# A change to a kernel

A Trainium2 kernel in raw Bass. Each change is traced through the code before it is run; then its result is given, and at the end why.

## The inputs

From the reference program:

~~~python
D_MODEL = 2048
BATCH = 1
SEQ = 256
DEPTH = 1
D_MIX = D_MODEL
C_CONV = D_MIX // 2
HEAD_DIM = 64
N_HEADS = (D_MIX - C_CONV) // HEAD_DIM
N_KV = 2
GROUP = N_HEADS // N_KV
ATTN_W = N_HEADS * HEAD_DIM
KV_W = N_KV * HEAD_DIM
CONV_WIDTH = 31
WINDOW = 128
BLOCK = 128
LN_EPS = 1e-5
NEG_INF = -1e30
DEEPNORM_ALPHA = (2 * DEPTH) ** 0.25
DEEPNORM_BETA = (8 * DEPTH) ** -0.25
SPLIT_SIZES = (C_CONV, C_CONV, C_CONV, ATTN_W, KV_W, KV_W, ATTN_W)
D_IN = sum(SPLIT_SIZES)
SPLIT_POINTS = tuple(int(p) for p in np.cumsum(SPLIT_SIZES)[:-1])
MEM_LEN = 256
EPS = 1e-6
NEG = -1e30
BIG = 1e30
NSA_HEADS = 8
NSA_KV_HEADS = 2
NSA_GROUP = NSA_HEADS // NSA_KV_HEADS
NSA_DK = 128
NSA_DV = 128
CMP_LEN = 32
CMP_STRIDE = 16
CMP_HIDDEN = 256
SEL_BLOCK = 64
SEL_TOP = 16
WINDOW_2 = 512
NSA_QBLOCK = 64
GLA_HEADS = 4
GLA_DK = 128
GLA_DV = 256
GLA_GATE_RANK = 16
GLA_GATE_NORM = 16.0
GLA_CHUNK = 64
D_MIX_2 = NSA_HEADS * NSA_DV + GLA_HEADS * GLA_DV
MEM_HEADS = 4
MEM_DH = 128
def setup_inputs(seed=0):
    out = dict(first_inputs(seed))
    for name, value in second_inputs(seed + 1).items():
        if name != "x":
            out[name + "_2"] = value
    return out
def setup_inputs(seed=0):
    import zlib
    import numpy as np
    out = dict(_drawn_inputs(seed))
    spreads = {}
    factors = {'b_in': 7.48,
     'conv_b': 6.968,
     'conv_ln_g': 2.712,
     'conv_ln_b': 8.0,
     'sinks': 8.0,
     'g_q_2': 2.92,
     'g_kc_2': 7.798,
     'g_ks_2': 5.559,
     'g_kw_2': 5.297,
     'b_gk_2': 3.714,
     'g_gla_out_2': 3.132,
     'g_cross_2': 8.0,
     'g_mem_2': 8.0,
     'g_cq_2': 8.0,
     'g_ck_2': 8.0,
     'g_ffn_2': 8.0}
    for name, (base, spread) in spreads.items():
        noise = np.random.default_rng([zlib.crc32(name.encode()), seed]).standard_normal(out[name].shape)
        drawn = base * np.exp(spread * noise) if base else spread * noise
        out[name] = jnp.asarray(drawn.astype(out[name].dtype))
    for name, factor in factors.items():
        out[name] = (out[name] * factor).astype(out[name].dtype)
    return out
~~~

## The kernel

This version passes the check below. Parts that the changes do not touch are left out, as marked.

~~~python
from contextlib import ExitStack
import concourse.bass as bass
from concourse import mybir
P = 128
ALU = mybir.AluOpType
ACT = mybir.ActivationFunctionType
F32 = mybir.dt.float32
F32R = mybir.dt.float32r
I32 = mybir.dt.int32
U8 = mybir.dt.uint8
AX_X = mybir.AxisListType.X
T = 256
TT = T // P
D = 2048
KT = D // P
NG = 512
STEP = 2
CHUNK = 4
# ... lines 19 to 22 left out
TAPS = 31
HEADS = 16
HD = 64
# ... lines 26 to 30 left out
QH = 8
DK = 128
NCMP = (T - 32) // 16 + 1
# ... lines 34 to 36 left out
MH = 4
# ... lines 38 to 43 left out
def stack_kernel(nc, a, out):
# ... lines 45 to 55 left out
    for name, col, n in (("cm0", 0, 512), ("cm1", T, 512),
                         ("q0", 3 * C, 512), ("q1", 3 * C + 512, 512), ("kv", 4 * C, 256),
                         ("cm2", 2 * T, 512), ("cm3", 3 * T, 512),
                         ("ag0", 4 * C + 256, 512), ("ag1", 4 * C + 768, 512),
                         ("ga0", 2 * C, 512), ("ga1", 2 * C + 512, 512)):
# ... lines 61 to 81 left out
    G = {g["name"]: g for g in groups}
# ... lines 83 to 96 left out
    for g in groups:
        for c in range(g["kt"] // CHUNK):
# ... lines 99 to 101 left out
            src = g["w"].rearrange("(k p) n -> p k n", p=P)[:, k:k + CHUNK, g["col"]:g["col"] + g["n"]]
            chunks.append(dict(src=src, n=g["n"], k=CHUNK, step=g["s0"] + 2 * c, group=g))
            if g["name"].startswith("cm"):
# ... lines 105 to 107 left out
            for i, (name, j) in enumerate(compress_after):
                if g["s0"] + STEP * c == G[name]["s0"] + j // STEP * STEP + 4:
                    chunks.append(dict(src=compress_src[i], n=256, k=8, step=None, group=None, direct=i))
# ... lines 111 to 117 left out
    with ExitStack() as ctx:
        def sem(name):
            return ctx.enter_context(nc.semaphore(name))
# ... lines 121 to 145 left out
        cols = const("cols", [P, 197])
        idle_root = const("idle_root", [P, 8])
        convw = const("convw", [P, 8, 32])
        sinks = const("sinks", [P, HEADS])
        bias = const("bias", [P, 2, NG])
# ... lines 151 to 161 left out
        ps_g = [[ctx.enter_context(nc.psum_tensor(f"ps_g{p}{t}", [P, NG], F32)) for t in range(TT)]
                for p in range(2)]
        ps_m = [ctx.enter_context(nc.psum_tensor(f"ps_m{i}", [P, NG], F32)) for i in range(4)]
# ... lines 165 to 203 left out
        def evacuated(e, g, later=None):
            e.wait_ge(s_free[pair_of(g)], TT * (g["turn"] + 1) + plus(later, TT))
        def psum_ready(e, g, later=None):
            e.wait_ge(s_used, g["s0"] + g["ns"] + plus_steps(later))
# ... lines 208 to 220 left out
        def build_pe(pe, name, src, before=None, only=None, later=None):
            u0, n = builds[name]
            turn = UNITS_GU if name.startswith("gu") else 4
            for u in (range(n) if only is None else only):
# ... lines 225 to 230 left out
                for k in range(2):
                    for t in range(TT):
                        last = pe.transpose(build_bank(name, u)[:, (2 * k + t) * P:(2 * k + t + 1) * P],
                                            src(2 * u + k, t), ident[:])
                last.then_inc(s_xt, 1)
        def build_act(act, name, dst, gain=None, before=None, only=None, later=None, offset=None):
            u0, n = builds[name]
            for u in (range(n) if only is None else only):
# ... lines 239 to 241 left out
                bank = build_bank(name, u)
                if gain is None:
                    act.copy(dst(2 * u, 2).rearrange("p k t -> p (k t)"), bank[:]).then_inc(s_xh, 1)
                else:
                    for k in range(2):
                        dst_k, src_k = dst(2 * u + k, 1).rearrange("p k t -> p (k t)"), bank[:, k * T:(k + 1) * T]
                        if offset is None:
                            last = act.activation(dst_k, src_k, ACT.Copy, scale=gain(2 * u + k))
                        else:
                            last = act.activation(dst_k, src_k, ACT.Identity, scale=gain(2 * u + k),
                                                  bias=offset(2 * u + k))
                    last.then_inc(s_xh, 1)
        def build_dve(dve, name, dst_hi, dst_lo, gain=None, only=None, later=None):
            u0, n = builds[name]
            for u in (range(n) if only is None else only):
                dve.wait_ge(s_xh, u0 + u + 1 + plus(later, UNITS_GU))
                bank = build_bank(name, u)
                if gain is None:
                    dve.tensor_tensor(dst_lo(2 * u, 2).rearrange("p k t -> p (k t)"), bank[:],
                                      dst_hi(2 * u, 2).rearrange("p k t -> p (k t)").bitcast(F32),
                                      ALU.subtract).then_inc(s_xl, 1)
                else:
                    for k in range(2):
                        last = dve.scalar_tensor_tensor(
                            out=dst_lo(2 * u + k, 1).rearrange("p k t -> p (k t)"), in0=bank[:, k * T:(k + 1) * T],
# ... lines 267 to 279 left out
        def gemm(pe, g, j, opH, opL, before=None, later=None, used=1, each=None):
# ... lines 281 to 321 left out
        def gemm_T(pe, g, j, before=None):
# ... lines 323 to 328 left out
            for k in range(STEP):
# ... lines 330 to 337 left out
                for ct in range(n // P):
                    wh = step_view(hi, s)[:, k * n + ct * P:k * n + (ct + 1) * P]
                    wl = step_view(lo, s)[:, k * n + ct * P:k * n + (ct + 1) * P]
                    dst = ps_g[pair_of(g)][ct // 2][:, (ct % 2) * T:(ct % 2 + 1) * T]
                    pe.matmul(dst, wh, aH[:, kk, :], start=first and ct % 2 == 0, stop=False)
                    pe.matmul(dst, wh, aL[:, kk, :], start=False, stop=False)
                    last = pe.matmul(dst, wl, aH[:, kk, :], start=False, stop=final and ct % 2 == 1)
# ... lines 345 to 372 left out
        bias_groups = ["kv", "ag0", "ag1", "wo0", "wo1", "wo2", "wo3"]
        bias_used = sem("output_bias_added")
        def bias_slot(e, name):
            i = bias_groups.index(name)
            e.wait_ge(s_bias[i % 2], 16 * (i // 2 + 1))
            return bias[:, i % 2, :G[name]["n"]]
# ... lines 379 to 381 left out
        hT = put("hT", 136, [P, 8, T + TAPS - 1])
        cT = put("cT", 145.25, [P, 8, T])
        stg = put("stg", 153.25, [P, TT, NG])
        kT = put("kT", 157.25, [P, KVH, T])
        v_sb = put("v_sb", 159.25, [P, TT, P])
# ... lines 387 to 390 left out
        k_dup = put("k_dup", 163.25, [P, TT, KVH, 2, HD])
# ... lines 392 to 399 left out
        sq_sb = put("sq_sb", 136, [P, 8, T])
        yaH = put("yaH", 120, [P, 8, T], F32R)
        yaL = put("yaL", 181.75, [P, 8, T], F32R)
        param_rows = put("param_rows", 112, [P, P])
        pe_rows = put("pe_rows", 112.5, [96, P])
        cw_rows = put("cw_rows", 113, [TAPS, C])
        CB, CLG, CLB, GM, GC, GME, GF, BGK, GQ, GKC, GKS, GKW, GCQ, GCK = (
            0, 8, 16, 24, 40, 56, 72, 88, 92, 93, 94, 95, 96, 97)
        GNS, GGL = 98, 99
        PEK, PEV, BCV, BCG, BGA, BQ = 101, 133, 165, 173, 181, 189
        row_loads = [("conv_b", CB, 8), ("conv_ln_g", CLG, 8), ("conv_ln_b", CLB, 8), ("g_mix_2", GM, 16),
                     ("g_cross_2", GC, 16), ("g_mem_2", GME, 16), ("g_ffn_2", GF, 16), ("b_gk_2", BGK, 4),
                     ("g_q_2", GQ, 1), ("g_kc_2", GKC, 1), ("g_ks_2", GKS, 1), ("g_kw_2", GKW, 1),
                     ("g_cq_2", GCQ, 1), ("g_ck_2", GCK, 1), ("g_nsa_out_2", GNS, 1), ("g_gla_out_2", GGL, 2)]
        N_PAR = 16 * (len(row_loads) + 3 + 1 + 1 + 1)
        s_cols = sem("param_columns_in_psum")
        s_colsb = sem("param_columns_ready")
# ... lines 417 to 422 stand in the diff
        s_sm = sem("scores_shifted")
        s_exp = sem("exp_done")
        s_pb = sem("probs_blocks_transposed")
        s_pw = sem("probs_blocks_stored")
        s_pr = sem("probs_T_loaded")
        s_pv = sem("pv_done")
        s_yn = sem("pv_normalized")
        s_yat = sem("attn_gated")
        s_lns = sem("conv_ln_sums")
        s_lnw = sem("conv_ln_weights_ready")
        s_lnp = sem("conv_ln_parts_copied")
        s_lnd = sem("conv_centered")
        s_lnq = sem("conv_squared")
        s_lnv = sem("conv_variance_ready")
        s_lnt = sem("conv_ln_root_ready")
        s_lnx = sem("conv_normalized")
        s_lny = sem("conv_through_silu")
# ... lines 440 to 477 left out
        off_bias = small_at["bias"]
# ... lines 479 to 581 left out
        s_gE = sem("level_exponents")
        s_gX = sem("level_decays")
        s_gQ = sem("level_operands")
        s_gP = sem("level_products")
        s_gS = sem("level_scores_taken")
        s_gB = sem("blocks_of_32_placed")
        s_go = sem("gla_out")
        s_goc = sem("gla_out_copied")
        s_y2n = sem("nsa_rows_ready")
        s_y2g = sem("gla_rows_ready")
        s_rl = sem("gla_gate_ready")
        s_mem = sem("mem_landed")
        s_kept = sem("memory_operand_stored")
        s_kkept = sem("memory_keys_stored")
        s_back = sem("memory_operand_and_keys_back")
        kept_hi = nc.dram_tensor("kept_hi", (P, KT, T), F32R, kind="Internal").ap()
        kept_lo = nc.dram_tensor("kept_lo", (P, KT, T), F32R, kind="Internal").ap()
# ... lines 599 to 605 stand in the diff
            def load(c, src=None, later=None):
                ch = chunks[c]
                if c >= NRAW:
                    old = chunks[c - NRAW]
                    if old["step"] is None:
                        sp.wait_ge(s_direct, old["direct"] + 1)
                    else:
                        sp.wait_ge(s_lo, old["step"] + 2 + plus_steps(later))
                dst = raw[:, c % NRAW, :ch["k"] * ch["n"]].rearrange("p (k n) -> p k n", k=ch["k"])
                if "halves" in ch:
                    for ks, landed in (((0, 1), s_first[0]), ((1, STEP), s_first[1]), ((STEP, CHUNK), s_raw[0])
                                       ) if c == 0 else (((0, CHUNK), s_raw[c % NRAW]),):
                        for h in range(2):
                            sp.dma_start(dst[:, slice(*ks), h * T:(h + 1) * T], ch["halves"][h][:, slice(*ks), :]
                                         ).then_inc(landed, 16)
                else:
                    sp.dma_start(dst, ch["src"] if src is None else src).then_inc(s_raw[c % NRAW], 16)
            for c, ch in enumerate(chunks[:G["fg0"]["c0"]]):
# ... lines 624 to 636 left out
                if g is not None and g["name"] in bias_groups and c == g["c0"]:
                    i = bias_groups.index(g["name"])
                    if 2 <= i < 5:
                        evacuated(sp, G[bias_groups[i - 2]])
# ... lines 641 to 643 left out
                    sp.dma_start(bias[:, i % 2, :g["n"]], b[g["col"]:g["col"] + g["n"]].partition_broadcast(P)
# ... lines 645 to 669 left out
            for j in range(3):
                evacuated(sp, G[f"fd1{j}"])
# ... lines 672 to 683 left out
        def _(pool):
# ... lines 685 to 701 left out
            def layer_two_constants():
# ... lines 703 to 715 left out
                own(pool.tensor_scalar(distc[:], distc[:], 15.5, 1.0, ALU.add, ALU.mult))
# ... lines 717 to 733 left out
            pool.memset(hT[:, :, 0:TAPS - 1], 0.0).then_inc(s_pad, 1)
# ... lines 735 to 753 left out
            evacuated(pool, G["mk"])
# ... lines 755 to 761 left out
            pool.wait_ge(s_xl, built("y2", KT))
            pool.dma_start(ckn[:].rearrange("p t h d -> p t (h d)"), kept_keys).then_inc(s_back, 16)
            pool.wait_ge(s_back, 16)
            pool.dma_start(mH[:], kept_hi).then_inc(s_back, 16)
            pool.dma_start(mL[:], kept_lo).then_inc(s_back, 16)
            for i in range(FF // NG):
                pool.wait_ge(s_hb, i + 1)
                for q in range(4):
                    for t in range(TT):
                        pool.dma_start(turned[:, :, :, t, q, :].rearrange("b r k c -> r k b c"),
                                       hb[32 * q:32 * q + 32, t, :].rearrange("r (k b c) -> r k b c", k=4, b=4)
                                       ).then_inc(s_hw, 16)
                pool.wait_ge(s_hw, 16 * 4 * TT * (i + 1))
                pool.dma_start(hnT[:].rearrange("p k t -> p (k t)"), turned.rearrange("b r k t a c -> (b r) (k t a c)")
                               ).then_inc(s_hr, 16)
        WINDOW_CONSTS = 7
        POOL_CONSTS = 19
        after_kv = G["kv"]["s0"] + 8
# ... lines 780 to 786 stand in the diff
        gla_units = {("w2o1first", 1): (4, 5), ("w2o1first", 2): (6,), ("w2o1first", 3): (7,)}
        y2_units = {3: (0,), 4: (1,), 6: (2, 3)}
        @block.tensor
        def _(pe):
            pe.wait_ge(s_pool, 2)
            def x_T(us):
                build_pe(pe, "x", lambda k, t: x[:, t, k * P:(k + 1) * P],
                         lambda u: pe.wait_ge(s_x[u // 2], 16), only=us)
            x_T([0, 1])
            def param_columns():
                pe.wait_ge(s_par, N_PAR)
                pe.wait_ge(s_xl, built("x", KT))
                pe.transpose(ps_m[2][:, 0:NCOL], param_rows[0:NCOL, :], ident[0:NCOL, 0:NCOL])
                pe.transpose(ps_m[2][:, NCOL:197], pe_rows[:, :], ident[0:96, 0:96]).then_inc(s_cols, 1)
                for c in range(8):
                    last = pe.transpose(ps_m[3][:, 32 * c:32 * c + TAPS], cw_rows[:, c * P:(c + 1) * P],
                                        ident[0:TAPS, 0:TAPS])
                last.then_inc(s_cols, 1)
            def k_T():
                evacuated(pe, G["kv"])
                pe.wait_ge(s_colsb, 2)
                for h in range(KVH):
                    for t in range(TT):
                        last = pe.transpose(ps_m[2][:, h * T + t * P:h * T + (t + 1) * P],
                                            k_dup[:, t, h].rearrange("p a b -> p (a b)"), ident[:])
                last.then_inc(s_qt, 1)
            def scores(u):
                if u == 0:
                    evacuated(pe, G["q0"])
                    evacuated(pe, G["q1"])
                    pe.wait_ge(s_qT, 1)
                if u >= 1:
                    pe.wait_ge(s_sm, u)
                k = u // (HEADS // KVH // 2)
                for h in range(2):
                    r = h * HD
                    pe.matmul(ps_m[h][:, 0:P], qT[r:r + HD, u, 0:P], kT[r:r + HD, k, 0:P], start=True, stop=True)
                for h in range(2):
                    r = h * HD
                    last = pe.matmul(ps_m[h][:, P:3 * P], qT[r:r + HD, u, P:T], kT[r:r + HD, k, :],
                                     start=True, stop=True)
# ... lines 828 to 842 stand in the diff
                    scores(pair_slot[p])
                for h in range(2):
                    if p - PV - h in pair_slot:
                        pv(pair_slot[p - PV - h], h)
            def channel_parts(i, src):
                if i == 0:
                    pe.wait_ge(s_pool, WINDOW_CONSTS)
                    pe.wait_ge(s_xl, built("yattn", 8))
                    pe.wait_ge(s_conv, conv_units)
                else:
                    pe.wait_ge(s_lnp, 1)
                    pe.wait_ge(s_lnq, 2)
                for c in range(8):
                    q = 32 * (c % 4)
                    last = pe.matmul(ps_m[1][q:q + 32, 0:T], ones[:, 0:32], src[:, c, :], start=(c < 4), stop=(c >= 4),
                                     tile_position=(0, q))
                last.then_inc(s_lns, 1)
            def channel_mean(i):
# ... lines 861 to 869 left out
            for g in groups[:11]:
                for j in range(g["ns"]):
                    p = g["s0"] + j
                    if g["name"] in ("kv", "ag0", "ag1"):
# ... lines 874 to 883 left out
                    if p - 1 in GATE:
                        h = GATE.index(p - 1)
                        build_pe(pe, "yattn", lambda k, t: q_sb[:, t, k * P:(k + 1) * P], before_y,
                                 only=range(2 * h, 2 * h + 2))
                    if p == LN:
                        channel_parts(0, cT)
# ... lines 890 to 919 left out
            def unit_begin(ready=None):
                if t2[0] >= 1:
                    pe.wait_ge(s_t2c, t2[0])
                if isinstance(ready, str):
                    evacuated(pe, G[ready])
# ... lines 925 to 1034 left out
            def level_products(i):
                bank = ps_m[2 + i % 2]
# ... lines 1037 to 1045 left out
                if i <= SMALL:
                    for h in range(TT):
                        for g_ in range(GH):
                            for q in range(4):
# ... lines 1050 to 1055 left out
                                last = pe.matmul(bank[32 * q:32 * q + 32, o:o + 32], l_, r_, start=True, stop=True,
                                                 tile_position=(0, 32 * q))
                elif i < 8:
                    L = 2 ** (i - 1)
                    for h in range(TT):
                        for g_ in range(GH):
                            for b in range(0, P, 2 * L):
                                at = g_ * T + h * P + b
                                o = (h * GH + g_) * L
                                last = pe.matmul(bank[b:b + L, o:o + L], ops[:, at:at + L], ops[:, at + L:at + 2 * L],
                                                 start=True, stop=True, tile_position=(0, b))
                else:
                    for g_ in range(GH):
                        last = pe.matmul(bank[:, g_ * P:(g_ + 1) * P], ops[:, g_ * T:g_ * T + P],
# ... lines 1070 to 1162 left out
            def hq_T(u):
                evacuated(pe, G[f"w2o{u // 2}"])
                build_pe(pe, "hq", lambda k, t: x[:, t, k * P:(k + 1) * P], only=[u])
            def cross_T(buf, h, rows=None):
# ... lines 1167 to 1169 left out
                else:
                    evacuated(pe, G[rows])
# ... lines 1172 to 1203 left out
            def pv3(u):
# ... lines 1205 to 1207 left out
                if u == 2:
                    evacuated(pe, G["mv"])
# ... lines 1210 to 1249 left out
            def hf_T(us):
                build_pe(pe, "hf", lambda k, t: x[:, t, k * P:(k + 1) * P],
                         lambda u: evacuated(pe, G[f"co{u // 2}"]), only=us)
# ... lines 1253 to 1290 left out
                        last.then_inc(s_used, 1)
                if t == 0:
                    last.then_inc(s_last, 1)
        @block.scalar
        def _(act):
            for s in range(2):
                build_act(act, "x", A(aH), only=[s])
                split_hi(act, s)
            def silu_gate(j):
                evacuated(act, G[f"ag{j}"])
                act.activation(stg[:], stg[:], ACT.Silu).then_inc(s_stga, 1)
            def conv_gate(j):
                g = G[f"cm{j}"]
                psum_ready(act, g)
                act.wait_ge(s_colsb, 1)
                if j >= 2:
                    evacuated(act, G[f"cm{j - 2}"])
                for c in range(2):
# ... lines 1309 to 1314 stand in the diff
                for ct in range(4):
                    last = act.activation(dst(ct), ps_g[pair_of(g)][ct // 2][:, (ct % 2) * T:(ct % 2 + 1) * T], func,
                                          bias=cols[:, b + ct:b + ct + 1])
                    if ct % 2:
                        last.then_inc(s_free[pair_of(g)], 1)
            def k_T():
                act.wait_ge(s_qt, 1)
                act.copy(kT[:].rearrange("p k t -> p (k t)"), ps_m[2][:]).then_inc(s_qT, 1)
            def exps(u):
                act.wait_ge(s_sm, u + 1)
                for h in range(2):
                    n, row = 2 * u + h, sS[:, 2 * (u % 2) + h, :]
                    act.activation(row[:, 0:P], row[:, 0:P], ACT.Exp, bias=mx[:, n, 0:1], accum_out=den[:, n, 0:1])
                    act.activation(row[:, P:], row[:, P:], ACT.Exp, bias=mx[:, n, 1:2], accum_out=den[:, n, 1:2])
                    last = act.activation(esk[:, n, :], mx[:, n, :], ACT.Exp, bias=sinks[:, n:n + 1])
                last.then_inc(s_exp, 1)
            def attn_slot(p):
                if p - EX in pair_slot:
# ... lines 1333 to 1336 left out
            def conv_silu(q):
                act.wait_ge(s_lnx, q + 1)
                for c in (2 * q, 2 * q + 1):
                    last = act.activation(cT[:, c, :], cT[:, c, :], ACT.Silu, scale=cols[:, CLG + c:CLG + c + 1],
                                          bias=cols[:, CLB + c:CLB + c + 1])
                last.then_inc(s_lny, 1)
            def conv_hi(q):
                act.wait_ge(s_lng, q + 1)
                act.copy(aH[:, 8 + 2 * q:10 + 2 * q, :], cT[:, 2 * q:2 * q + 2, :]).then_inc(s_ych, 1)
            def col(c):
                return cols[:, c:c + 1]
            def squares(src, sums, scratch, count, ts=range(TT)):
                for t in ts:
                    act.activation(scratch, src[:, t, :], ACT.Square, accum_out=sums[:, t:t + 1]).then_inc(s_sqs, 1)
                    act.wait_ge(s_sqs, count + t + 1)
            for g in groups[:17]:
                for j in range(g["ns"]):
                    p = g["s0"] + j
                    here = (g["name"], j)
                    if g["i"] == 0 and j < 6:
                        build_act(act, "x", A(aH), only=[j + 2])
                    if g["i"] == 0 and j == 0:
                        split_hi(act, 2)
                    split_hi(act, p + LEAD)
# ... lines 1361 to 1366 stand in the diff
                        columns("q1", lambda ct: qT[:, 4 + ct, :], ACT.Identity, BQ + 4)
                    if p == KT_AT + 1:
                        k_T()
                    attn_slot(p)
                    for h in range(2):
                        if p == GATE[h] - 1:
                            silu_gate(h)
                        if p == GATE[h] + 2:
                            build_act(act, "yattn", A(yaH), only=range(2 * h, 2 * h + 2))
                    if here == ("ga1", 0):
                        columns("ga0", lambda ct: gT[:, ct, :], ACT.Silu, BGA)
                    if p == LN + 1:
                        part_copy(0)
                    if p == LN + 2:
                        for h in range(2):
                            act.wait_ge(s_lnd, h + 1)
                            act.activation(sq_sb[:, 4 * h:4 * h + 4, :], cT[:, 4 * h:4 * h + 4, :], ACT.Square
# ... lines 1384 to 1390 left out
                    if here == ("wo0first", 0):
                        columns("ga1", lambda ct: gT[:, 4 + ct, :], ACT.Silu, BGA + 4)
# ... lines 1393 to 1418 left out
            def bank0(*copies):
                act.wait_ge(s_t2, t2[0] + 1)
                for out_, in_, scale in copies:
                    last = act.copy(out_, in_) if scale is None else act.activation(out_, in_, ACT.Copy, scale=scale)
# ... lines 1423 to 1440 left out
            def heads2(dst, h, scale):
                bank0((dst[:, h:h + 2, :].rearrange("p h t -> p (h t)"), ps_m[0][:], scale))
# ... lines 1443 to 1449 left out
            def exps2(u):
                act.wait_ge(s_sm2, u + 1)
                act.activation(sS2[:, u % 2, 0:P], sS2[:, u % 2, 0:P], ACT.Exp, bias=mx2[:, u, 0:1],
                               accum_out=den2[:, u, 0:1])
                act.activation(sS2[:, u % 2, P:], sS2[:, u % 2, P:], ACT.Exp, bias=mx2[:, u, 1:2],
# ... lines 1455 to 1465 left out
            def level_exp(i):
                act.wait_ge(s_gE, i)
                act.activation(E[i % 2][:], E[i % 2][:], ACT.Exp, scale=1.0 / 16.0).then_inc(s_gX, 1)
# ... lines 1469 to 1474 left out
            def log_sigmoid(part):
# ... lines 1476 to 1478 left out
                elif part == 1:
                    act.wait_ge(s_z, 1)
                    act.activation(QK[1][:], QK[1][:], ACT.Exp, scale=-1.0).then_inc(s_z, 1)
                else:
                    act.wait_ge(s_z, 2)
                    act.activation(QK[1][:], QK[1][:], ACT.Ln, bias=1.0).then_inc(s_z, 1)
# ... lines 1485 to 1510 left out
            for g in groups[18:31]:
                for j in range(g["ns"]):
# ... lines 1513 to 1558 left out
                    if here == ("nwin", 5):
                        act.wait_ge(s_c2v, HIDTV_CLEARED)
                        act.wait_ge(s_t2, t2[0] + 1)
                        for hk in range(2):
                            for kv in range(KVH):
                                src = ps_m[0][:, hk * 32 + kv * NCMP:hk * 32 + (kv + 1) * NCMP]
                                last = act.activation(hidTv[:, hk, kv, :, 0:NCMP],
                                                      src.unsqueeze(1).to_broadcast([P, 4, NCMP]), ACT.Silu)
# ... lines 1567 to 1574 left out
                    if here == ("lq1", 1):
                        evacuated(act, G["glq0"])
# ... lines 1577 to 1583 left out
                    if here in (("lk", 3), ("lk", 4)):
                        i = j - 3
                        act.wait_ge(s_t2, t2[0] + 1)
                        for h in (2 * i, 2 * i + 1):
                            last = act.activation(gz[:, h * T:(h + 1) * T], ps_m[0][:, (h % 2) * T:(h % 2 + 1) * T],
                                                  ACT.Identity, bias=col(BGK + h))
# ... lines 1590 to 1619 left out
            for g in groups[31:37]:
                for j in range(g["ns"]):
                    split_hi(act, g["s0"] + j + LEAD)
                    if (g["name"], j) == ("w2o0first", 0):
                        evacuated(act, G["lr1"])
                        evacuated(act, G["lar0"])
                        act.activation(rl[:, :, 0:768], rl[:, :, 0:768], ACT.Silu)
                    if (g["name"], j) == ("w2o0first", 1):
                        evacuated(act, G["lr2"])
# ... lines 1629 to 1642 left out
            def exps3(u):
                act.wait_ge(s_sm3, u + 1)
                for t in range(TT):
                    last = act.activation(sS3[:, u, t, :], head_bank(u)[:, t * T:(t + 1) * T], ACT.Exp,
                                          scale=ss_cq[:, t * MH + u:t * MH + u + 1], bias=mx3[:, u, t:t + 1],
# ... lines 1648 to 1652 left out
            for g in groups[37:39]:
                for j in range(g["ns"]):
# ... lines 1655 to 1658 left out
                    if here in (("mq", 2), ("mq", 5)):
                        evacuated(act, G["w2o2"])
                        evacuated(act, G["w2o3"])
# ... lines 1662 to 1695 left out
            def gate_up(i, hidden=None, at=None, later=None):
# ... lines 1697 to 1704 left out
                for j in range(8):
# ... lines 1706 to 1708 left out
                    if j == 0:
# ... lines 1710 to 1712 left out
                        if i >= 1:
                            evacuated(act, G[f"fu{i - 1}"], later)
                        for t in range(TT):
                            act.activation(sg[:, t, :], ps_g[pair_of(g)][t][:], ACT.Silu, scale=ss_x3[:, t:t + 1]
# ... lines 1717 to 1735 left out
        def _(dve):
# ... lines 1737 to 1750 left out
            dve.tensor_copy(cols[:], ps_m[2][:, 0:197]).then_inc(s_colsb, 1)
            dve.wait_ge(s_cols, 2)
            dve.tensor_copy(convw[:, :, 0:TAPS], ps_m[3][:, 0:256].rearrange("p (c k) -> p c k", c=8)[:, :, 0:TAPS]
                            ).then_inc(s_colsb, 1)
# ... lines 1755 to 1763 left out
                    b = slice(32 * q, 32 * q + 32)
                    dve.tensor_tensor(lmask[b, 0:SMALL, :], ge[b, 0:SMALL, b], ge[b, 1:SMALL + 1, b], ALU.subtract)
                    last = dve.tensor_copy(lmask[b, SMALL, :], ident[b, b])
                link(last)
            def evac_gate(j):
                g = G[f"ag{j}"]
                psum_ready(dve, g)
                b = bias_slot(dve, f"ag{j}")
                for t in range(TT):
                    dve.tensor_tensor(stg[:, t, :], ps_g[pair_of(g)][t][:], b, ALU.add).then_inc(s_free[pair_of(g)], 1)
            def conv_input(j):
                g = G[f"cm{j}"]
                psum_ready(dve, g)
                dve.wait_ge(s_stga, j + 1)
                for c in range(2):
                    ct = 2 * j + c
                    dve.scalar_tensor_tensor(out=hT[:, ct, TAPS - 1:], in0=ps_g[pair_of(g)][0][:, c * T:(c + 1) * T],
# ... lines 1781 to 1805 stand in the diff
                    dve.wait_ge(s_pool, WINDOW_CONSTS)
                    link(dve.tensor_scalar(nsk[:], sinks[:], -1.0, None, ALU.mult))
                dve.wait_ge(s_sc, u + 1)
                if u >= 2:
                    dve.wait_ge(s_pb, u - 1)
                for h in range(2):
                    last = dve.scalar_tensor_tensor(out=sS[:, b + h, :], in0=ps_m[h][:, 0:3 * P], scalar=HD ** -0.5,
                                                    in1=mask1[:], op0=ALU.mult, op1=ALU.add)
                link(last)
                two = mx[:, 2 * u:2 * u + 2, :]
                dve.tensor_reduce(two[:, :, 0], sS[:, b:b + 2, 0:P], AX_X, ALU.max, negate=True)
                link(dve.tensor_reduce(two[:, :, 1], sS[:, b:b + 2, P:], AX_X, ALU.max, negate=True))
                dve.tensor_tensor(two, two, nsk[:, 2 * u:2 * u + 2].unsqueeze(2).to_broadcast([P, 2, TT]),
                                  ALU.min).then_inc(s_sm, 1)
            def probs_blocks(u):
                b = 2 * (u % 2)
                dve.wait_ge(s_exp, u + 1)
                if u >= 2:
                    dve.wait_ge(s_pw, 16 * 4 * (u - 1))
                dve.transpose(sB[:, u % 2], sS[:, b:b + 2, :].rearrange("p h c -> p (h c)")).then_inc(s_pb, 1)
            def normalize(u):
                two = slice(2 * u, 2 * u + 2)
# ... lines 1828 to 1836 stand in the diff
                dve.wait_ge(s_stga, 5 + j)
                dve.wait_ge(s_yn, 4 * (j + 1))
                dve.tensor_tensor(q_sb[:, :, j * NG:(j + 1) * NG], q_sb[:, :, j * NG:(j + 1) * NG], stg[:],
                                  ALU.mult).then_inc(s_yat, 1)
            def center(h):
                dve.wait_ge(s_lns, 2)
                four = cT[:, 4 * h:4 * h + 4, :]
                dve.tensor_tensor(four, four, ps_m[0][:, 0:T].unsqueeze(1).to_broadcast([P, 4, T]),
                                  ALU.subtract).then_inc(s_lnd, 1)
            def conv_rstd():
                dve.wait_ge(s_lns, 4)
                dve.tensor_scalar(rstd_sb[:], ps_m[2][:, 0:T], LN_EPS, None, ALU.add).then_inc(s_lnv, 1)
                dve.wait_ge(s_lnt, 1)
                link(dve.reciprocal(rstd_sb[:], rstd_sb[:]))
            def conv_scale(q):
                two = cT[:, 2 * q:2 * q + 2, :]
                dve.tensor_tensor(two, two, rstd_sb[:].unsqueeze(1).to_broadcast([P, 2, T]), ALU.mult).then_inc(s_lnx, 1)
            def conv_gated(q):
                evacuated(dve, G["ga0" if q < 2 else "ga1"])
                dve.wait_ge(s_lny, q + 1)
                two = cT[:, 2 * q:2 * q + 2, :]
                dve.tensor_tensor(two, two, gT[:, 2 * q:2 * q + 2, :], ALU.mult).then_inc(s_lng, 1)
            def conv_lo(q):
                dve.wait_ge(s_ych, q + 1)
                dve.tensor_tensor(aL[:, 8 + 2 * q:10 + 2 * q, :], cT[:, 2 * q:2 * q + 2, :],
                                  aH[:, 8 + 2 * q:10 + 2 * q, :].bitcast(F32), ALU.subtract).then_inc(s_ycl, 1)
            def conv_share(p):
                kv, rate = G["kv"]["s0"], 0
# ... lines 1865 to 1871 stand in the diff
                    rate = 4
                conv(min(rate, conv_units - conv_at[0]))
            def kv_evac():
                g = G["kv"]
                psum_ready(dve, g)
                b = bias_slot(dve, "kv")
                for t in range(TT):
                    src = ps_g[pair_of(g)][t]
                    for d in range(2):
                        dve.tensor_tensor(k_dup[:, t, :, d, :], src[:, 0:P].rearrange("p (k d) -> p k d", k=KVH),
                                          b[:, 0:P].rearrange("p (k d) -> p k d", k=KVH), ALU.add)
                    dve.tensor_tensor(v_sb[:, t, :], src[:, P:2 * P], b[:, P:2 * P], ALU.add
                                      ).then_inc(s_free[pair_of(g)], 1)
            for p in range(8, LN + 11):
                keep_up(p)
                for c in range(4):
                    if p == G[f"cm{c}"]["s0"] + 8:
# ... lines 1889 to 1897 left out
                for h in range(2):
                    if p == G[f"ag{h}"]["s0"] + 8:
                        evac_gate(h)
                    if p == GATE[h]:
                        gate_attn(h)
                    if p == GATE[h] + 3:
                        build_dve(dve, "yattn", A(yaH), A(yaL), only=range(2 * h, 2 * h + 2))
                if p == GATE[1] - 1:
                    dve.memset(wsum[:], 1.0 / (32 * C)).then_inc(s_lnw, 1)
                if p == LN:
                    conv(conv_units - conv_at[0])
# ... lines 1909 to 1931 left out
            def mem_lo(u):
                build_dve(dve, "mem", A(keysH), keys_lo, lambda k: cols[:, GME + k:GME + k + 1], only=[u])
            for j in range(4):
# ... lines 1935 to 1942 left out
                for t in range(TT):
                    last = dve.scalar_tensor_tensor(out=x[:, t, c], in0=x[:, t, c], scalar=ALPHA, in1=b,
                                                    op0=ALU.mult, op1=ALU.add)
# ... lines 1946 to 1952 left out
                for t in range(TT):
                    dve.tensor_tensor(x[:, t, c], x[:, t, c], ps_g[pair_of(g)][t][:], ALU.add
                                      ).then_inc(s_free[pair_of(g)], 1)
                evacuated(dve, g)
# ... lines 1957 to 1961 left out
            link(dve.tensor_scalar(var_ln, mv[:, :, 1], LN_EPS, None, ALU.add))
# ... lines 1963 to 1968 left out
            def variance(ap, n, eps=EPS):
                dve.tensor_scalar(ap, ap, 1.0 / n, eps, ALU.mult, ALU.add).then_inc(s_var, 1)
# ... lines 1971 to 1974 left out
            def layer_norm_rows(c0, c1):
# ... lines 1976 to 1979 left out
                for t in range(TT):
                    last = dve.scalar_tensor_tensor(out=x[:, t, c0:c1], in0=x[:, t, c0:c1], scalar=var_ln[:, t:t + 1],
                                                    in1=ln_rows[:, 1, c0:c1], op0=ALU.mult, op1=ALU.add)
                last.then_inc(s_xn, 1)
            def h_lo(us):
                build_dve(dve, "h", A(aH), A(aL), lambda k: cols[:, GM + k:GM + k + 1], only=us)
# ... lines 1986 to 2003 left out
            link(dve.tensor_scalar(colq, cols[:, GQ:GQ + 1], float(DK) ** -0.5, None, ALU.mult))
            dve.wait_ge(s_act, 4)
            link(dve.tensor_tensor(ss, ss_parts[:, 0], ss_parts[:, 1], ALU.add))
# ... lines 2007 to 2011 left out
            def evac_rows(name, dst, a0=0, a1=None):
# ... lines 2013 to 2016 left out
                evacuated(dve, g)
            def head_squares(rows, scratch, sums):
                link(dve.tensor_tensor(scratch, rows, rows, ALU.mult))
                link(dve.tensor_reduce(sums, scratch, AX_X, ALU.add))
# ... lines 2021 to 2032 left out
            def kv_rows(i, name, v_):
# ... lines 2034 to 2038 left out
                evacuated(dve, g)
# ... lines 2040 to 2053 left out
            dve.tensor_reduce(fold[:], ident[:].rearrange("p (a b) -> p b a", b=32), AX_X, ALU.add)
# ... lines 2055 to 2057 left out
            for i, (src, pe0) in enumerate(((kcT, PEK), (vcT, PEV))):
                dve.wait_ge(s_t2c, i + 1)
                for h in range(2):
                    for kv in range(KVH):
                        last = dve.tensor_tensor(
                            kp[:, i, 16 * h:16 * h + 16, kv * NCMP:(kv + 1) * NCMP],
                            src[:, kv, 16 * h:16 * h + 16 * NCMP].rearrange("p (n b) -> p b n", b=16),
                            cols[:, pe0 + 16 * h:pe0 + 16 * h + 16].unsqueeze(2).to_broadcast([P, 16, NCMP]), ALU.add)
# ... lines 2066 to 2074 left out
            link(dve.tensor_reduce(ss_c, sq_c[:], AX_X, ALU.add))
# ... lines 2076 to 2085 left out
            src = ps_m[3][:, 0:256].rearrange("p (t h n) -> p t h n", t=TT, h=QH)
            for h in range(QH):
                last = dve.scalar_tensor_tensor(out=pc[:, :, h, 0:NCMP], in0=distc[:, :, 0:NCMP],
                                                scalar=2.0 ** -(h + 1), in1=src[:, :, h, 0:NCMP], op0=ALU.mult,
                                                op1=ALU.add)
# ... lines 2091 to 2097 left out
            link(dve.tensor_reduce(denc, pcv, AX_X, ALU.add))
# ... lines 2099 to 2117 left out
            for t in range(TT):
                dve.scalar_tensor_tensor(out=gates[:, t, :], in0=ps_g[pair_of(g)][t][:, 0:24], scalar=r2[:, t:t + 1],
                                         in1=bgate[:], op0=ALU.mult, op1=ALU.add)
                last = take(g, t, stg2[:, t, 0:T], 24, 24 + T)
                last.then_inc(s_free[pair_of(g)], 1)
            evacuated(dve, g)
            def softmax2(u):
# ... lines 2125 to 2128 left out
                link(dve.scalar_tensor_tensor(out=sS2[:, u % 2, :], in0=dist2[:], scalar=2.0 ** -(h + 1),
                                              in1=ps_m[2][:, 0:3 * P], op0=ALU.mult, op1=ALU.add))
                dve.tensor_reduce(mx2[:, u, 0:1], sS2[:, u % 2, 0:P], AX_X, ALU.max, negate=True)
                dve.tensor_reduce(mx2[:, u, 1:2], sS2[:, u % 2, P:], AX_X, ALU.max, negate=True).then_inc(s_sm2, 1)
            def normalize2(u):
# ... lines 2134 to 2139 left out
                for t in range(TT):
                    last = dve.scalar_tensor_tensor(out=yn[:, t, h, :], in0=ps_m[1][:, t * DK:(t + 1) * DK],
                                                    scalar=rden2[:, u, t:t + 1], in1=yn[:, t, h, :], op0=ALU.mult,
                                                    op1=ALU.add)
# ... lines 2144 to 2156 left out
            for i in range(4, 31):
# ... lines 2158 to 2165 left out
                if i in (29, 30):
                    for h in (2 * i - 58, 2 * i - 57):
                        last = dve.tensor_tensor_scan(gb[:, h, :], ones[:], gz[:, h * T:(h + 1) * T], 0.0, ALU.mult, ALU.add)
# ... lines 2169 to 2172 left out
                if i == 16:
# ... lines 2174 to 2179 left out
                    evacuated(dve, g)
# ... lines 2181 to 2205 left out
            def level_take(i):
                dve.wait_ge(s_gP, i + 1)
                bank = ps_m[2 + i % 2]
                if i <= SMALL:
                    dve.wait_ge(s_gS, i + 1)
                    l = SMALL if i == 0 else i - 1
                    dve.copy_predicated(s32[:].rearrange("p h g q -> p (h g) q"),
                                        lmask[:, l, :].unsqueeze(1).to_broadcast([P, TT * GH, 32]),
                                        bank[:, 0:T].rearrange("p (x q) -> p x q", q=32)).then_inc(s_gS, 1)
                elif i < 8:
                    L = level_size(i)
                    for b in range(0, P, 2 * L):
                        last = dve.tensor_copy(sT[b:b + L, 0:TT, :, b + L:b + 2 * L],
                                               bank[b:b + L, 0:TT * GH * L].rearrange("p (h g q) -> p h g q", h=TT, g=GH))
                    last.then_inc(s_gS, 1)
                else:
                    dve.tensor_copy(sT[:, 2], bank[:].rearrange("p (g q) -> p g q", g=GH)).then_inc(s_gS, 1)
# ... lines 2223 to 2251 left out
            evacuated(dve, g)
            def y2_lo(us):
                build_dve(dve, "y2", y2_hi_at, y2_lo_at,
                          lambda k: cols[:, GNS:GNS + 1] if k < 8 else cols[:, GGL + k % 2:GGL + k % 2 + 1], only=us)
# ... lines 2256 to 2282 left out
            def residual(name, later=None):
# ... lines 2284 to 2286 left out
                for t in range(TT):
                    c = x[:, t, bass.ds(j * NG + plus(later, 2 * NG), NG)]
                    dve.tensor_tensor(c, c, ps_g[pair_of(g)][t][:], ALU.add).then_inc(s_free[pair_of(g)], 1)
            def hq_lo(u):
                build_dve(dve, "hq", A(aH), A(aL), lambda k: cols[:, GC + k:GC + k + 1], only=[u])
            def cross_rows(name, scale, dst):
                g = G[name]
                psum_ready(dve, g)
                for t in range(TT):
                    dve.tensor_scalar(dst[:, t].rearrange("p h d -> p (h d)"), ps_g[pair_of(g)][t][:], scale[:, t:t + 1],
                                      None, ALU.mult).then_inc(s_free[pair_of(g)], 1)
                evacuated(dve, g)
# ... lines 2299 to 2333 left out
            link(dve.tensor_scalar(colcq, cols[:, GCQ:GCQ + 1], float(DK) ** -0.5, None, ALU.mult))
# ... lines 2335 to 2380 left out
            def hf_lo(us):
                build_dve(dve, "hf", A(aH), A(aL), lambda k: cols[:, GF + k:GF + k + 1], only=us)
# ... lines 2383 to 2395 left out
            def gate_up(i, hidden=None, at=None, later=None):
# ... lines 2397 to 2407 left out
                evacuated(dve, G[f"fg{i}"], later)
# ... lines 2409 to 2413 left out
                evacuated(dve, g, later)
# ... lines 2415 to 2436 left out
            for t in range(TT):
# ... lines 2438 to 2441 left out
                for h in range(2):
                    c = slice(3 * NG + h * T, 3 * NG + (h + 1) * T)
                    dve.tensor_tensor(x[:, t, c], x[:, t, c], ps_g[pair_of(g)][t][:, h * T:(h + 1) * T], ALU.add
# ... lines 2445 to 2465 left out
~~~

## The check

Each version is built for the chip and then run in the instruction-level simulator with its race detector on. The run must end, and the outputs must be finite and agree with the reference within bounds. A version can fail by a data race, a semaphore race, a deadlock, NaN or inf, wrong values, a read of memory that it has not written, or a refusal by the build. The simulator fills memory that was never written with NaN and refuses most reads of bytes that still belong to an earlier tile.

## Change 1, to the kernel above

~~~diff
--- before.py
+++ after.py
@@ -417,6 +417,7 @@
         s_stga = sem("staged_through_act")
         s_pad = sem("conv_input_padded")
         s_conv = sem("conv_taps")
+        s_tap0 = sem("conv_first_tap")
         s_qt = sem("qk_transposed")
         s_qT = sem("qk_T_ready")
         s_sc = sem("scores")
@@ -599,7 +600,7 @@
         kept_keys = nc.dram_tensor("kept_keys", (P, TT, MH * DK), F32, kind="Internal").ap()
         def keys_lo(k, n):
             return keysL[k // 8][:, k % 8:k % 8 + n, :]
-        conv_units = 8 * TAPS
+        conv_units = 8 * (TAPS - 1)
         n_dve = [0]
         @block.sync
         def _(sp):
@@ -780,7 +781,7 @@
         KT_AT = after_kv + 2
         pair_slot = {after_kv + 4 + 3 * u: u for u in range(HEADS // 2)}
         SM, EX, TB, PV, NM = 1, 2, 3, 8, 10
-        GATE = [G["ag1"]["s0"] + 3, G["ga0"]["s0"] + 5]
+        GATE = [G["ag1"]["s0"] + 4, G["ga0"]["s0"] + 5]
         LN = G["ga1"]["s0"] + 3
         first_wo = G["wo0first"]["s0"]
         nsa_units = {3 + 2 * u if u < 7 else 10 + u: u for u in range(2 * QH)}
@@ -828,15 +829,15 @@
                 last.then_inc(s_sc, 1)
             def pv(u, h):
                 pe.wait_ge(s_pr, 16 * (u + 1))
-                if u >= 1:
-                    pe.wait_ge(s_yn, u)
+                if u >= 2:
+                    pe.wait_ge(s_yn, u - 1)
                 k = u // (HEADS // KVH // 2) * HD
-                o = (u % 2) * T + h * HD
+                bank, o = ps_m[2 + u % 2], h * HD
                 p0, p1, p2 = [pT[:, u % 2, 3 * h + j, :] for j in range(3)]
-                pe.matmul(ps_m[3][:, o:o + HD], p0, v_sb[:, 0, k:k + HD], start=True, stop=True)
+                pe.matmul(bank[:, o:o + HD], p0, v_sb[:, 0, k:k + HD], start=True, stop=True)
                 o += P
-                pe.matmul(ps_m[3][:, o:o + HD], p1, v_sb[:, 0, k:k + HD], start=True, stop=False)
-                pe.matmul(ps_m[3][:, o:o + HD], p2, v_sb[:, 1, k:k + HD],
+                pe.matmul(bank[:, o:o + HD], p1, v_sb[:, 0, k:k + HD], start=True, stop=False)
+                pe.matmul(bank[:, o:o + HD], p2, v_sb[:, 1, k:k + HD],
                           start=False, stop=True).then_inc(s_pv, 1)
             def attn_slot(p):
                 if p in pair_slot:
@@ -1309,6 +1310,13 @@
                     last = act.activation(stg[:, j % 2, c * T:(c + 1) * T], ps_g[pair_of(g)][1][:, c * T:(c + 1) * T],
                                           ACT.Sigmoid, bias=cols[:, BCG + 2 * j + c:BCG + 2 * j + c + 1])
                 last.then_inc(s_stga, 1)
+            def first_tap(j):
+                evacuated(act, G[f"cm{j}"])
+                act.wait_ge(s_pad, 1)
+                act.wait_ge(s_colsb, 2)
+                for ct in (2 * j, 2 * j + 1):
+                    act.activation(cT[:, ct, :], hT[:, ct, 0:T], ACT.Identity, scale=convw[:, ct, 0:1],
+                                   bias=cols[:, CB + ct:CB + ct + 1]).then_inc(s_tap0, 1)
             def columns(name, dst, func, b):
                 g = G[name]
                 psum_ready(act, g)
@@ -1361,6 +1369,8 @@
                     for c in range(4):
                         if p == G[f"cm{c}"]["s0"] + 8:
                             conv_gate(c)
+                        if p == G[f"cm{c}"]["s0"] + 9:
+                            first_tap(c)
                     if here == ("q1", 0):
                         columns("q0", lambda ct: qT[:, ct, :], ACT.Identity, BQ)
                     if here == ("kv", 0):
@@ -1781,25 +1791,21 @@
                                              scalar=cols[:, BCV + ct:BCV + ct + 1],
                                              in1=stg[:, j % 2, c * T:(c + 1) * T], op0=ALU.add, op1=ALU.mult
                                              ).then_inc(s_free[pair_of(g)], 1)
-            conv_order = [(j, k, c) for j in range(4) for k in range(TAPS) for c in range(2)]
+            conv_order = [(j, k, c) for j in range(4) for k in range(1, TAPS) for c in range(2)]
             conv_at = [0]
             def conv(n):
                 for j, k, c in conv_order[conv_at[0]:conv_at[0] + n]:
                     i = conv_at[0]
                     conv_at[0] += 1
                     ct = 2 * j + c
-                    if k == 0 and c == 0:
-                        dve.wait_ge(s_pad, 1)
-                        evacuated(dve, G[f"cm{j}"])
-                    src = hT[:, ct, k:k + T]
-                    w = convw[:, ct, k:k + 1]
-                    if k == 0:
-                        dve.tensor_scalar(cT[:, ct, :], src, w, cols[:, CB + ct:CB + ct + 1], ALU.mult,
-                                          ALU.add).then_inc(s_conv, 1)
+                    if k == 1:
+                        dve.wait_ge(s_tap0, ct + 1)
+                        if c == 0:
+                            evacuated(dve, G[f"cm{j}"])
                     else:
                         dve.wait_ge(s_conv, i - 1)
-                        dve.scalar_tensor_tensor(out=cT[:, ct, :], in0=src, scalar=w, in1=cT[:, ct, :],
-                                                 op0=ALU.mult, op1=ALU.add).then_inc(s_conv, 1)
+                    dve.scalar_tensor_tensor(out=cT[:, ct, :], in0=hT[:, ct, k:k + T], scalar=convw[:, ct, k:k + 1],
+                                             in1=cT[:, ct, :], op0=ALU.mult, op1=ALU.add).then_inc(s_conv, 1)
             def softmax(u):
                 b = 2 * (u % 2)
                 if u == 0:
@@ -1828,9 +1834,8 @@
                 dve.wait_ge(s_pv, 2 * u + 2)
                 link(dve.tensor_tensor(den[:, two, :], den[:, two, :], esk[:, two, :], ALU.add))
                 link(dve.reciprocal(rden[:, two, :], den[:, two, :]))
-                o = (u % 2) * T
                 dve.tensor_tensor(q_sb[:, :, 2 * u * HD:2 * (u + 1) * HD].rearrange("p t (h d) -> p t h d", h=2),
-                                  ps_m[3][:, o:o + T].rearrange("p (t h d) -> p t h d", t=TT, h=2),
+                                  ps_m[2 + u % 2][:, 0:T].rearrange("p (t h d) -> p t h d", t=TT, h=2),
                                   rden[:, two, :].rearrange("p h t -> p t h").unsqueeze(3).to_broadcast([P, TT, 2, HD]),
                                   ALU.mult).then_inc(s_yn, 1)
             def gate_attn(j):
@@ -1865,7 +1870,7 @@
                 if 9 <= p < kv:
                     rate = 4
                 elif kv <= p < after_kv:
-                    rate = 1
+                    rate = 0
                 elif after_kv <= p < G["ag1"]["s0"]:
                     rate = 3
                 elif G["ag1"]["s0"] <= p < LN:
~~~

### Trace

1. The diff, hunk by hunk:
 - A new semaphore `s_tap0`.
 - `conv_units` goes from 248 to 240.
 - `GATE[0]` moves from `ag1.s0 + 3` to `+ 4`.
 - `pv` writes bank `ps_m[2 + u % 2]` at columns 0:256, and its wait on `s_yn` goes from `u` (u >= 1) to `u - 1` (u >= 2).
 - ScalarE gains `first_tap(j)`, which reads `hT`, `convw` and `cols` and writes `cT`, with two increments of `s_tap0`.
 - It is called at `cm{c}.s0 + 9`.
 - `conv_order` drops k = 0, and DVE waits `s_tap0` at k == 1. DVE no longer waits `s_pad`.
 - `normalize` reads the new bank.
 - The `conv_share` rate during kv falls from 1 to 0.

2. Step numbers. The 16-k-tile groups take 8 steps each: cm0 0, cm1 8, q0 16, q1 24, kv 32, cm2 40, cm3 48, ag0 56, ag1 64, ga0 72, ga1 80. So `after_kv` is 40, `KT_AT` 42, the pair slots are 44+3u (44 to 65), `GATE` is [68, 77] and `LN` is 83. `pv(u,0)` falls at 52+3u, `pv(u,1)` at 53+3u, and normalize nominally at 54+3u.

3. Does the weaker wait in `pv` protect its bank? For u=0 and u=1 the banks are `ps_m[2]` and `ps_m[3]`, both without an earlier pv. For u=2 the bank is `ps_m[2]`, last read by normalize(0). The wait is `s_yn >= 1`, and each normalize increments `s_yn` once, so normalize(0) is complete. For u=7 the wait is 6, meaning normalize(5) is done, the last reader of `ps_m[3]`. While PE writes bank 2+u%2, normalize(u-1) may read the other bank, and different banks do not collide. Reader and writer use the same formula, so parity agrees.

4. Does normalize(u) read while PE still writes? `dve.wait_ge(s_pv, 2 * u + 2)` requires both heads. The next write into that bank is pv(u+2), gated on `s_yn >= u + 1`, that is, normalize(u) done. Closed.

5. Accumulation bits in the shared bank. For h=0, p0 starts at column 0 and is complete. p1 starts at 128 and clears the bits of the bank, then p2 adds to 128:192 immediately after, with no start between. For h=1 the same occurs at 64 and 192. The Trainium skill's PSUM page says that `first_mm` clears bits and leaves data, so the finished columns stay. Columns written are 0:64, 128:192, 64:128 and 192:256, and normalize reads 0:256 as (t h d) with t stride 128 and h stride 64. This matches, and nothing is left unwritten.

6. Who else holds `ps_m[2]` before pv(0) at step 52? `k_T` transposes into it at step 42, and ScalarE copies it out with `s_qT`. `scores(0)` at 44 executes `pe.wait_ge(s_qT, 1)`, earlier on the same PE queue. The parameter columns in `ps_m[2]` and `ps_m[3]` are read by DVE before `s_colsb` reaches 2, and `k_T` waits for 2. Both banks are free.

7. Who uses `ps_m[2]` after the pvs begin? `conv_rstd` reads it after `LN`. `channel_parts(0)` waits `s_xl` for all of yattn, which depends on `gate_attn(1)` and so on `s_yn >= 8`. That order holds.

8. The yattn builds are the other candidates. The first half is built at PE step 69, between pv(5,1) at 68 and pv(6,0) at 70. Could it lie in `ps_m[2]`, which pv(6) would overwrite? `build_bank` and `before_y` are left out. The printed `turn` of 4 and the 8 x units ahead point to a four-bank rotation, which would put yattn units 0 and 1 on `ps_m[0]` and `ps_m[1]`. Those last served scores(7) at 65. Units 2 and 3 would then fall on banks 2 and 3 at step 78, after `gate_attn(1)` has waited `s_yn >= 8`. This rotation is not printed, so it remains a residual risk, not a finding.

9. `first_tap` inputs. `hT[:, ct, 30:]` is written by `conv_input(j)`, whose two instructions each increment `s_free`, and `evacuated(act, G[f"cm{j}"])` waits for both. The padding is covered by `s_pad`. `convw` and `cols` are covered by `s_colsb >= 2`. Operands are SBUF fp32 with [P,1] scale and bias, and Identity computes scale*x+bias, the old tap 0. Legal, same value.

10. DVE side. For j=0, unit 0 (ct 0, k=1) waits `s_tap0 >= 1` and unit 1 waits `>= 2`. Increments come from ScalarE in ct order 0 to 7, so ct+1 names the right write. Unit i with k >= 2 waits `s_conv >= i - 1`. Its predecessor on the same ct is unit i-2, and i-1 completions of an in-order queue include it. For i=2 the wait is 1. For i=60 (j=1, k=1) it is `s_tap0 >= 3`, then i=62 waits 61. The last, i=239, waits 238. `channel_parts` waits `conv_units` = 240, equal to 4*30*2.

11. DVE dropped `s_pad`, yet k=1 reads padding columns 1:30. Is that ordered? The pool memset precedes `s_pad`, ScalarE waits on it before tap 0, and DVE waits on `s_tap0`. The chain closes. The same chain covers `convw` for DVE's scalar operand.

12. Can the new wait deadlock? At ScalarE step 9, `first_tap(0)` needs DVE's `conv_input(0)` at step 8, which needs PE steps 0 to 7 and `conv_gate(0)`, earlier on ScalarE. DVE needs the tap at its own step 9, after `keep_up(9)`. This has the same shape as the step 8 exchange, where DVE already waits for `conv_gate` after ScalarE's `split_hi(8 + LEAD)`.

13. Pacing of later groups. Steps 9 to 31 at rate 4 give 92 units, kv gives 0, and steps 40 to 48 at 3 give 119. So unit 120, the first of cm2, is issued at DVE step 49. `conv_input(2)` is at 48 and `first_tap(2)` at ScalarE step 49. It waits for DVE step 48, which needs exps only of older slots (exps(0) at 46). No cycle. Had the kv rate stayed 1, unit 120 would be issued at step 46, before `conv_input(2)` on the same queue: its wait on cm2 would hang. Rate 0 avoids that. cm1's unit 60 comes at step 24 against its tap at 17. cm3's unit 180 comes at step 68 (164 units through 63, then 4 a step) against its tap at 57. Through step 82 the total is 164+76 = 240.

14. The moved gate. `silu_gate(0)` goes to 67 after `evac_gate(0)` at 64, `gate_attn(0)` to 68, PE build 69, ScalarE 70, DVE 71. `evac_gate(1)` overwrites `stg` at 72, later on the DVE queue than the read at 68, and in between DVE waits on `s_conv` for taps issued after that read. `s_stga` is 5 by then, as waited.

15. Reuse of `hT`: `sq_sb` overwrites it from ScalarE after `s_lnd`, which follows all DVE taps and, through `s_tap0`, the ScalarE reads. Closed.

16. Weighing. No fault follows from the printed lines. The riskiest access is ScalarE's write of `cT` consumed by DVE, closed by `dve.wait_ge(s_tap0, ct + 1)`. The second is bank `ps_m[2]` under pv, closed by `s_qT` before and `s_yn` between. The unprinted yattn bank choice is the main doubt. The forecast is a pass.

Verdict before the run: it passes the check (chance of passing: 84 in 100).

### Result

The version passed the check. It also gave the right result on a Trainium2 chip.

## Why change 1 passed

A near version deadlocked:

~~~text
DeadlockException: Deadlock detected!
simulate(): machine quiescent with 40 timeline(s) still parked — deadlock:
  core 0 I-11978: parked on SemWait { wait: SyncWait { sync_type: semaphore, id: 136, ant_name: Some("conv_first_tap"), wait_mode: sem_ge_imm, wait_value: Some(5), wait_reg: None }, receive_overhead_ns: 11 }
  core 0 I-2414: parked on SemWait { wait: SyncWait { sync_type: semaphore, id: 111, ant_name: Some("lo_ready"), wait_mode: sem_ge_imm, wait_value: Some(51), wait_reg: None }, receive_overhead_ns: 29 }
~~~

From that version to this one:

~~~diff
--- before.py
+++ after.py
@@ -1871,5 +1871,5 @@
                     rate = 4
                 elif kv <= p < after_kv:
-                    rate = 1
+                    rate = 0
                 elif after_kv <= p < G["ag1"]["s0"]:
                     rate = 3
~~~

The likeliest break is a DVE tap issued ahead of work later on its own queue. The first cm2 tap waits `dve.wait_ge(s_tap0, ct + 1)`. ScalarE's `first_tap(2)` raises that semaphore only after `evacuated(act, G[f"cm{j}"])`, so after both instructions of `conv_input(2)`. Those stand on the DVE queue at step 48.

Each group now has 60 DVE units, so cm2 begins at unit 120, with ct 4 and a wait for 5. Steps 9 to 31 issue 92 units. With `rate = 1` over the eight kv steps the total is 100, and three per step from 40 reaches unit 120 at step 46. DVE would then park before `conv_input(2)`. The near version's message shows this: a wait for 5 on "conv_first_tap". The wait for 51 on "lo_ready" is likely a consumer starved because DVE stopped.

With `rate = 0`, step 48 ends at 119 units and unit 120 comes at step 49, after the input. In the kernel before the change, groups had 62 units; unit 124 came at step 48 even with rate 1, the same step as `conv_input(2)`, and that passed.

The rule is from the code: a wait must not precede, on one in-order queue, the work its increment depends on. The Trainium skill's PSUM page gives VectorE a strict FIFO.

The trace in hindsight. The forecast was right. Step 13 decided it: it counted 92, then 119 units through step 48, placed unit 120 at 49, and placed it at 46 for rate 1, which the near version's deadlock bears out. Step 10 gives the wait value 5 for ct 4 by its ct+1 rule.

Step 8 rested on a guessed four-bank rotation for the yattn builds, since `build_bank` and `before_y` are left out; the pass in the simulator and the right result on the chip show no harm from the real choice, but do not confirm the rotation. Step 12 leans on the left-out order within step 9, and the completed run settles that no hang arises there.

To carry over. When the first operation of a chain moves to another engine, so that a queue waits for a result which depends on an instruction of its own, recount the issue schedule: dropped units make later groups' waits come earlier, possibly before the work that feeds them.
